# A change to a kernel

A Trainium2 kernel in Tile. Each change is traced through the code before it is run; then its result is given, and at the end why.

## The reference

~~~python
import numpy as np
def setup_inputs():
    return {
        "x": np.random.randn(8192, 8192).astype(np.float32),
    }
def reference(x: np.ndarray) -> np.ndarray:
    a, b = np.split(x, 2, axis=-1)
    return a * (1 / (1 + np.exp(-b)))
import numpy as _np_drawn
_drawn = setup_inputs
def setup_inputs():
    _np_drawn.random.seed(32211537)
    return _drawn()
~~~

## The kernel

This version passes the check below.

~~~python
from contextlib import ExitStack
import concourse.bass as bass
import concourse.tile as tile
from concourse import mybir
from concourse._compat import with_exitstack
P = 128
R = 2
SLOTS = 2
QUARTERS = [slice(k * 1024, (k + 1) * 1024) for k in range(4)]
HALVES = [slice(0, 2048), slice(2048, 4096)]
SOFT = range(2, 21)
class _Program:
    def __init__(self, nc, x, out):
        self.nc = nc
        fp32 = mybir.dt.float32
        n_rows, n_cols = x.shape
        self.half = n_cols // 2
        self.n_tiles = n_rows // (P * R) + 1
        bounds = [0, *range(P, n_rows, P * R), n_rows]
        self.r = [(b - a) // P for a, b in zip(bounds, bounds[1:])]
        per = lambda t: [t[a:b].rearrange("(p r) m -> p (r m)", p=P) for a, b in zip(bounds, bounds[1:])]
        self.x, self.out = per(x), per(out)
        self.xs = [nc.alloc_sbuf_tensor(f"x_sb{s}", [P, R * n_cols], fp32).ap() for s in range(SLOTS)]
        self.os = [nc.alloc_sbuf_tensor(f"o_sb{s}", [P, R * self.half], fp32).ap() for s in range(SLOTS)]
        self.loaded = [nc.alloc_semaphore(f"loaded{s}") for s in range(SLOTS)]
        self.ready = [nc.alloc_semaphore(f"ready{s}") for s in range(SLOTS)]
        self.product = nc.alloc_semaphore("product")
        self.sigmoid = nc.alloc_semaphore("sigmoid")
        self.row = nc.alloc_semaphore("row")
        self.soft = [nc.alloc_semaphore(f"soft{s}") for s in range(SLOTS)]
        self.arrived = nc.alloc_semaphore("arrived")
        self.last = nc.alloc_semaphore("last")
        self.to_ready, self.stored, self.softs = [0] * SLOTS, [0] * SLOTS, [0] * SLOTS
        self.products = self.sigmoids = self.lasts = 0
        self.done = {}
    def load(self, i, rows=None, landed=None):
        s, rows = i % SLOTS, rows or slice(0, self.r[i])
        part = slice(rows.start * 2 * self.half, rows.stop * 2 * self.half)
        ins = self.nc.sync.dma_start(out=self.xs[s][:, part], in_=self.x[i][:, part])
        ins.then_inc(landed or self.loaded[s], 16)
        if i >= SLOTS:
            ins._wait_ge(self.product, self.done[i - SLOTS])
        return ins
    def work(self, i, pieces):
        nc, s = self.nc, i % SLOTS
        rows = self.xs[s].rearrange("p (r h m) -> p r h m", r=R, h=2)
        packed = self.os[s].rearrange("p (r m) -> p r m", r=R)
        waits = []
        for k, (r, c) in enumerate(pieces):
            b = rows[:, r, 1, c]
            sig = nc.scalar.activation(out=b, in_=b, func=mybir.ActivationFunctionType.Sigmoid)
            if k == 0:
                sig._wait_ge(self.loaded[s], 16 * (i // SLOTS + 1))
                self.to_ready[s] += 1 + self.stored[s]
                waits.append((self.ready[s], self.to_ready[s]))
                sig.then_inc(self.ready[s], 1)
                self.stored[s] = 0
            else:
                if i == 1 and r.start == 1 and c.start == 0:
                    sig._wait_ge(self.row, 16)
                self.sigmoids += 1
                waits.append((self.sigmoid, self.sigmoids))
                sig.then_inc(self.sigmoid, 1)
        for (r, c), wait in zip(pieces, waits):
            mul = nc.vector.tensor_mul(out=packed[:, r, c], in0=rows[:, r, 0, c], in1=rows[:, r, 1, c])
            mul._wait_ge(*wait)
            mul.then_inc(self.product, 1)
            self.products += 1
        self.done[i] = self.products
    def store(self, i, lo=0, hi=None, products=None):
        s, final = i % SLOTS, i == self.n_tiles - 1
        hi = self.r[i] * self.half if hi is None else hi
        queue = self.nc.sync if final else self.nc.gpsimd if i in SOFT else self.nc.scalar
        ins = queue.dma_start(out=self.out[i][:, lo:hi], in_=self.os[s][:, lo:hi])
        ins._wait_ge(self.product, self.done[i] if products is None else products)
        if final:
            self.lasts += 16
            ins.then_inc(self.last, 16)
        elif i in SOFT:
            self.softs[s] += 16
            ins.then_inc(self.soft[s], 16)
        else:
            self.stored[s] += 16
            ins.then_inc(self.ready[s], 16)
        if i - 1 in SOFT:
            self.relay(i - 1)
        return ins
    def relay(self, i):
        s = i % SLOTS
        self.nc.gpsimd.wait_ge(self.soft[s], self.softs[s]).then_inc(self.ready[s], 16)
        self.stored[s] += 16
    def trace(self):
        n, half = self.n_tiles, self.half
        one = slice(0, 1)
        whole = [(slice(0, R), slice(0, half))]
        by_row = [(slice(r, r + 1), slice(0, half)) for r in range(R)]
        by_half = [(slice(0, R), c) for c in HALVES]
        works = {0: [(one, c) for c in (QUARTERS[0], QUARTERS[1], HALVES[1])], 1: by_row,
                 n - 2: by_half, n - 1: [(one, c) for c in HALVES]}
        self.load(1, slice(0, 1))
        self.load(1, slice(1, 2), self.row)
        for i in range(n):
            self.work(i, works.get(i, whole))
            if i + SLOTS < n:
                self.load(i + SLOTS)
            if i == 0:
                self.store(0, 0, half // 4, 1)
                self.store(0, half // 4, half, 3)
            elif i < n - 1:
                self.store(i)
        for k, c in enumerate(HALVES):
            self.store(n - 1, c.start, c.stop, self.products - 1 + k)
    def close(self):
        nc, s = self.nc, (self.n_tiles - 2) % SLOTS
        for engine in (nc.scalar, nc.vector, nc.sync):
            engine.drain().then_inc(self.arrived, 1)
        nc.gpsimd.wait_ge(self.arrived, 3)
        nc.gpsimd.wait_ge(self.ready[s], self.to_ready[s] + self.stored[s])
        ids = sorted(h.num for h in (*self.loaded, *self.ready, self.product, self.sigmoid, self.row, *self.soft, self.arrived))
        assert ids == list(range(ids[0], ids[-1] + 1)) and self.last.num not in ids
        nc.gpsimd.dma_reset(range(ids[0], ids[-1] + 1))
        nc.gpsimd.sem_clear(range(ids[0], ids[-1] + 1))
        nc.gpsimd.drain()
        nc.sync.wait_ge(self.last, self.lasts).then_inc(self.last, -self.lasts)
def _launch_early(nc):
    SP = mybir.EngineType.SP
    entry, body = (b.instructions for b in nc.main_func.blocks[:2])
    load = next(i for i in body if i.engine == SP and i.opcode == "DMACopy")
    assert not load.sync_info.on_wait
    body.remove(load)
    where = next(k for k, i in enumerate(entry) if i.engine == SP and i.opcode == "Drain")
    entry.insert(where, load)
@with_exitstack
def kernel_body(
    ctx: ExitStack,
    tc: tile.TileContext,
    x: bass.AP,
    out: bass.AP,
):
    nc = tc.nc
    prog = _Program(nc, x, out)
    tc.info.no_tile_sem_insts.add(prog.load(0).ins.name)
    tc.close()
    tc.compile()
    _launch_early(nc)
    prog.trace()
    prog.close()
_INS = ['x']
_OUTS = [((8192, 4096), 'float32')]
def kernel(**inputs):
    import numpy as _np
    import concourse.bacc as _bacc
    import concourse.tile as _tile
    from concourse import mybir as _mybir
    from concourse.bass_utils import run_bass_kernel_spmd as _run
    nc = _bacc.Bacc("TRN2", target_bir_lowering=False, num_devices=1)
    arrays, args = {}, []
    for name in _INS:
        a = _np.ascontiguousarray(inputs[name])
        if a.dtype.kind in "iu":
            a = a.astype(_np.int64)
        arrays[f"in_{name}_dram"] = a
        args.append(nc.dram_tensor(f"in_{name}_dram", a.shape, _mybir.dt.from_np(a.dtype), kind="ExternalInput").ap())
    for i, (shape, dtype) in enumerate(_OUTS):
        dt = _mybir.dt.from_np(_np.dtype(dtype))
        args.append(nc.dram_tensor(f"out_{i}_dram", shape, dt, kind="ExternalOutput").ap())
    with _tile.TileContext(nc) as tc:
        kernel_body(tc, *args)
    r = _run(nc, [arrays], core_ids=[0])
    got = tuple(r.results[0][f"out_{i}_dram"] for i in range(len(_OUTS)))
    return got[0]
~~~

## The check

Each version is built for the chip and then run in the instruction-level simulator with its race detector on. The run must end, and the outputs must be finite and agree with the reference within bounds. A version can fail by a data race, a semaphore race, a deadlock, NaN or inf, wrong values, a read of memory that it has not written, or a refusal by the build. The simulator fills memory that was never written with NaN and refuses most reads of bytes that still belong to an earlier tile. Tile gives a tile its slot at its first write; tiles of one tag take their slots in the order in which the code first writes them, while other ready work may be reordered; a deadlock over slots is found when the kernel is built. The race detector takes semaphore waits and drains, with what follows from them, as order. Queue order serves between TensorE's matmuls and transposes, except in the row-tile case below; on another engine it does not order a compute instruction's write after an earlier compute instruction's read, whatever the distance. It also counts as data races, when nothing orders them, two engines on one PSUM bank and 32-partition quadrant, reads included; two matmuls from different row tiles of one tiling mode into one bank and quadrant; and two Pool instructions in which different Q7 cores both read or both write the same 16 partitions, the cores being counted from each operand's start partition. A wait on an engine's compute instruction covers its earlier compute instructions. Most reads of SBUF or PSUM bytes last written under another tensor's name are refused, padding included.

## Change 1, to the kernel above

~~~diff
--- before.py
+++ after.py
@@ -8,7 +8,7 @@
 SLOTS = 2
 QUARTERS = [slice(k * 1024, (k + 1) * 1024) for k in range(4)]
 HALVES = [slice(0, 2048), slice(2048, 4096)]
-SOFT = range(2, 21)
+SOFT = range(2, 29)
 class _Program:
     def __init__(self, nc, x, out):
         self.nc = nc
@@ -40,12 +40,16 @@
         ins.then_inc(landed or self.loaded[s], 16)
         if i >= SLOTS:
             ins._wait_ge(self.product, self.done[i - SLOTS])
+        if i - 3 in SOFT and i % 3 == 1:
+            self.relay(i - 3, self.nc.sync)
         return ins
     def work(self, i, pieces):
         nc, s = self.nc, i % SLOTS
         rows = self.xs[s].rearrange("p (r h m) -> p r h m", r=R, h=2)
         packed = self.os[s].rearrange("p (r m) -> p r m", r=R)
         waits = []
+        if i - SLOTS in SOFT and i % 3 == 2:
+            nc.vector.wait_ge(self.soft[s], self.softs[s])
         for k, (r, c) in enumerate(pieces):
             b = rows[:, r, 1, c]
             sig = nc.scalar.activation(out=b, in_=b, func=mybir.ActivationFunctionType.Sigmoid)
@@ -82,12 +86,12 @@
         else:
             self.stored[s] += 16
             ins.then_inc(self.ready[s], 16)
-        if i - 1 in SOFT:
-            self.relay(i - 1)
+        if i - 1 in SOFT and i % 3 == 0:
+            self.relay(i - 1, self.nc.gpsimd)
         return ins
-    def relay(self, i):
+    def relay(self, i, engine):
         s = i % SLOTS
-        self.nc.gpsimd.wait_ge(self.soft[s], self.softs[s]).then_inc(self.ready[s], 16)
+        engine.wait_ge(self.soft[s], self.softs[s]).then_inc(self.ready[s], 16)
         self.stored[s] += 16
     def trace(self):
         n, half = self.n_tiles, self.half
~~~

### Trace

1. The hunks, in order.
   - `SOFT = range(2, 29)`: stores 21 to 28 move from the Activation queue to the Pool queue; touches `soft[s]`, `ready[s]`, `os[s]`.
   - `load`: after the DMA, if `i - 3 in SOFT and i % 3 == 1`, `relay(i - 3, self.nc.sync)`.
   - `work`: if `i - SLOTS in SOFT and i % 3 == 2`, a bare Vector wait on `soft[s]`.
   - `store`: the Pool relay is kept only for `i % 3 == 0`.
   - `relay` takes an engine.

2. Sizes. `bounds` is 0, 128, 384, ..., 8064, 8192, so `n_tiles` is 33, tiles 0 and 32 having one row per partition. No buffer or semaphore is added, so space and the contiguous-id assertion in `close` are untouched.

3. Does every soft tile t in 2..28 get exactly one release of `os[t % 2]`?
   - t % 3 == 2 (2, 5, ..., 26): `store(t + 1)` has (t+1) % 3 == 0, so Pool relays. `store(27)` covers 26.
   - t % 3 == 1 (4, ..., 28): `load(t + 3)` has (t+3) % 3 == 1, so SP relays. It is called at trip t+1; for t = 28 that is `load(31)` at trip 29, and 31 < 33 holds.
   - t % 3 == 0 (3, ..., 27): `work(t + 2)` has (t+2) % 3 == 2, so Vector waits. The last is `work(29)`.
   
   The three residues partition the range. `load(4)` tests 1 and the early `load(1)` calls test -2, neither in `SOFT`, so no stray relay occurs.

4. Are the relay counts entered before `work(t + 2)` builds its wait? A trip runs `work(i)`, `load(i + 2)`, `store(i)`. For t = 4, trip 5 emits `load(7)`, then the SP relay with s = 0. `softs[0]` is 32 by then (stores 2 and 4), and `stored[0]` becomes 16. `work(6)` adds 1 + 16. For t = 5, `store(6)` relays in trip 6 and `work(7)` adds 17. For t = 3, `work(5)` finds `stored[1]` = 0, adds only 1, and waits `soft[1] >= 16`. Store 5 has not yet been counted, so the threshold is store 3's own total. The expected totals equal the increments emitted.

5. Does the Vector wait protect the overwrite? Store 3 reads `os[1]`; `work(5)` writes it with `tensor_mul`. `nc.vector.wait_ge(self.soft[s], self.softs[s])` is emitted on Vector before the loop that emits the multiplications, so the sequencer passes it before the write is dispatched. The Trainium skill says of DMA that only the full increment means the data has landed; 16 is the full value for one store. The matching activation writes only `xs`, so its lack of a wait on `soft` does no harm. The `os` hazard is closed.

6. Can a wait on `ready[s]` be met by the wrong increments? Contributors are the first activation (+1), a relay on Pool or SP (+16), and Activation-queue stores (+16 each). The activation of tile t+2 waits for its load, which waits `product >= done[t]`, hence after the multiplications of t passed their own `ready` wait. The relay of t follows store t, which also waits `done[t]`. Neither arrives an epoch early, and each threshold needs all of its epoch's increments. In a Vector-wait epoch the activation alone contributes.

7. Can a wait on `soft[s]` be met by mixed stores? Store t+2 waits `done[t + 2]`, whose multiplications run only after the release of t was observed: directly by Vector, or through `ready` from Pool or SP. So only one store per slot is in flight, which satisfies the skill's warning about two DMAs sharing a semaphore.

8. Does SP block itself? At trip 5 SP holds `load(7)` (waits `done[5]`), the relay of 4 (waits `soft[0] >= 32`), then at trip 6 `load(8)` (waits `done[6]`). `done[5]` needs Vector's wait on store 3, issued on Pool after `done[3]`. Store 4 needs `done[4]`, which precedes `done[5]`. Then the relay frees `mul(6)`, after which `load(8)` may go. Tile 6's own data comes from `load(6)`, issued before `load(7)`. No edge points backward.

9. Does Pool or Vector block? Pool near there runs store 3, relay 2, store 4, store 5, store 6, relay 5. Relay 2 is preceded by store 3 needing `done[3]`, which does not need relay 2, since tile 2's slot is next used by tile 4. Store 4 then follows relay 2. Relay 5 sits behind store 6, needing `done[6]`, which needs the SP relay of 4, not relay 5. Vector waiting for store 3 before tile 5 has finished tiles 3 and 4 already, so Pool can issue store 3. No cycle.

10. The end of the soft range. Store 28 is on Pool; slot 0. `load(31)` waits `done[29]`, then SP relays 28, freeing tile 30; `load(32)` follows and waits `done[30]`. Tile 29 is released by Vector's wait on store 27. Store 29 goes on the Activation queue, adding 16 to `ready[1]`; `store(29)` makes no relay since 29 % 3 is 2. `work(31)` then expects 1 + 16. Store 30 is included in `work(32)`'s threshold.

11. Are the clears ordered behind the new waits and increments? Vector and SP now wait on `soft`, and SP increments `ready`. `close` drains scalar, vector and sync, and Pool waits `arrived >= 3` before `sem_clear`. Soft DMAs 26, 27 and 28 were each observed by Pool, Vector or SP before those drains. Pool also waits `ready[1]` for store 31. Clears follow every use.

12. Legality. `engine.wait_ge(...).then_inc(...)` on SP has the form of the closing `nc.sync.wait_ge(self.last, ...).then_inc(...)`, with a compute-side increment of 16 the same as Pool's relay. `_launch_early` runs before `trace`, so it sees only `load(0)`, for which `0 - 3` is not in `SOFT`.

13. Weighing. No uncovered release, mixed count or cycle was found. The riskiest new access is the `tensor_mul` write into `os[1]` at tile 5 over store 3, with no relay into `ready`; `nc.vector.wait_ge(self.soft[s], self.softs[s])` closes it. The forecast is that the version passes.

Verdict before the run: it passes the check (chance of passing: 92 in 100).

### Result

The version passed the check. It also gave the right result on a Trainium2 chip.

## Why change 1 passed

A near version failed with a data race:

~~~text
RaceCondition: Single-core race (core 0)
WRITE(o_sb0) without proper synchronization with prior op READ(o_sb0) that updates soft0 to 16, but this WRITE only waited on soft0 >= 0. The prior op is SDMA packets on SWDGE queue 0 (qPoolDynamic) engines 0,1,2,3,4,5,6,7,8,9,10,11,12,13,14,15 (#0 on engine 0).
Prior Instruction I-104 :  PL DMACopy wait:S[product]>=6 out=[dt.float32@out_0_dram_set+1572864:[[8192, 128], [1, 8192]]] in=[dt.float32@o_sb0_set:[[8192, 128], [1, 8192]]] queue=qPoolDynamic mode=Copy oob_is_err=True cce_op=AluOpType.bypass single_packet=False ant_dge_precooked=False  update:S[soft0]+=16
[cut]
~~~

From that version to this one:

~~~diff
--- before.py
+++ after.py
@@ -87,5 +87,5 @@
             self.stored[s] += 16
             ins.then_inc(self.ready[s], 16)
-        if i - 1 in SOFT and i % 3 == 2:
+        if i - 1 in SOFT and i % 3 == 0:
             self.relay(i - 1, self.nc.gpsimd)
         return ins
~~~

Every soft store needs one release before its `os[t % 2]` is overwritten, and the change splits the releases by residue among three engines. A wrong residue leaves one class with none.

The line that keeps it right is `if i - 1 in SOFT and i % 3 == 0:`. It gives Pool tiles with t % 3 == 2. SP's `i - 3 in SOFT and i % 3 == 1` takes residue 1, and Vector's `i - SLOTS in SOFT and i % 3 == 2` takes residue 0. Together they cover tiles 2 to 28 once each.

The near version had `i % 3 == 2` in `store`. Pool then released residue 1, already relayed by SP, and nobody released residue 2. The message identifies store 2: `product` reaches 3 after tile 0, 5 after tile 1 and 6 after tile 2, and the output offset 1572864 is 384 × 4096, the start of tile 2. That store raises `soft0` to 16. The unnamed write is likely tile 4's `tensor_mul` into `os[0]`, and it had "only waited on soft0 >= 0".

In this version `store(3)` relays tile 2 into `ready[0]`, and `work(4)` waits for that 16. That the near version's write lacked a wait on the earlier DMA's completion comes from the message. The DMA page agrees that only the full increment means the data has landed.

The trace in hindsight. Step 3 decided it: it sorted tiles 2 to 28 by residue and found one release each, the partition that the near version breaks. Step 4 matched the thresholds to the increments. 

Step 13 ranked tile 5's write behind Vector's wait as riskiest; the near run failed on store 2's read, whose release is Pool's relay, and step 3 covers that too.

The pass agrees with steps 6 to 11, which found no mixed count, no cycle and no clear ahead of a use. The separate chip result was also right. No step rested on left-out lines.

To carry over. When buffer releases are divided among engines by a modulus, convert each condition to the tile it releases, since the offsets differ (`i - 1`, `i - 3`, `i - SLOTS`), and check that every tile in the range is released exactly once before its slot is rewritten.
